# A change to a kernel

A Trainium2 kernel in raw Bass. Each change is traced through the code before it is run; then its result is given, and at the end why.

## The inputs

From the reference program:

~~~python
D_MODEL = 2048
BATCH = 1
SEQ = 512
DEPTH = 1
D_MIX = D_MODEL
W_POOL = D_MIX // 4
W_CONV = D_MIX // 4
W_DSA = D_MIX // 4
W_NSA = D_MIX - W_POOL - W_CONV - W_DSA
HEAD_DIM = 128
POOL_WINDOWS = (2, 4, 8, 16)
N_POOL_GROUPS = len(POOL_WINDOWS)
POOL_GROUP = W_POOL // N_POOL_GROUPS
CONV_WIDTH = 31
DSA_HEADS = W_DSA // HEAD_DIM
IDX_HEADS = 8
IDX_DIM = 64
DSA_TOPK_MAX = 256
NSA_HEADS = W_NSA // HEAD_DIM
NSA_CMP_BLOCK = 32
NSA_CMP_STRIDE = 16
NSA_SEL_BLOCK = 64
NSA_SEL_TOPK = 16
NSA_WINDOW = 512
Q_BLOCK = 128
D_FF = ((8 * D_MODEL + 3 * 256 - 1) // (3 * 256)) * 256
DN_ALPHA = (2 * DEPTH) ** 0.25
DN_BETA = (8 * DEPTH) ** -0.25
ATTN_SCALE = HEAD_DIM ** -0.5
IDX_SCALE = (IDX_HEADS * IDX_DIM) ** -0.5
IN_SIZES = (
    W_POOL,
    W_CONV, W_CONV,
    W_DSA, HEAD_DIM, HEAD_DIM,
    IDX_HEADS * IDX_DIM, IDX_DIM, IDX_HEADS,
    W_NSA,
    HEAD_DIM, HEAD_DIM,
    HEAD_DIM, HEAD_DIM,
    HEAD_DIM, HEAD_DIM,
    NSA_HEADS * 3,
)
def setup_inputs(seed: int = 0) -> dict:
    key = jax.random.key(seed)
    ks = jax.random.split(key, 24)
    L = DEPTH
    def nrm(k, shape, scale):
        return jax.random.normal(k, shape, jnp.float32) * scale
    return {
        'x': nrm(ks[0], (BATCH, SEQ, D_MODEL), 1.0),
        'w_in': nrm(ks[1], (L, D_MODEL, D_IN), D_MODEL ** -0.5),
        'w_out': nrm(ks[2], (L, D_MIX, D_MODEL), D_MIX ** -0.5 * DN_BETA),
        'pool_w': nrm(ks[3], (L, N_POOL_GROUPS, POOL_GROUP, POOL_GROUP), POOL_GROUP ** -0.5),
        'pool_scale': 1.0 + nrm(ks[4], (L, W_POOL), 0.1),
        'conv_w': nrm(ks[5], (L, CONV_WIDTH, W_CONV), CONV_WIDTH ** -0.5),
        'conv_b': nrm(ks[6], (L, W_CONV), 0.02),
        'conv_ln_g': 1.0 + nrm(ks[7], (L, W_CONV), 0.05),
        'conv_ln_b': nrm(ks[8], (L, W_CONV), 0.02),
        'conv_pw_w': nrm(ks[9], (L, W_CONV, W_CONV), W_CONV ** -0.5),
        'conv_pw_b': nrm(ks[10], (L, W_CONV), 0.02),
        'cmp_pos_k': nrm(ks[11], (L, NSA_CMP_BLOCK, HEAD_DIM), 0.1),
        'cmp_pos_v': nrm(ks[12], (L, NSA_CMP_BLOCK, HEAD_DIM), 0.1),
        'cmp_k_w1': nrm(ks[13], (L, NSA_CMP_BLOCK * HEAD_DIM, HEAD_DIM), (NSA_CMP_BLOCK * HEAD_DIM) ** -0.5),
        'cmp_k_w2': nrm(ks[14], (L, HEAD_DIM, HEAD_DIM), HEAD_DIM ** -0.5),
        'cmp_v_w1': nrm(ks[15], (L, NSA_CMP_BLOCK * HEAD_DIM, HEAD_DIM), (NSA_CMP_BLOCK * HEAD_DIM) ** -0.5),
        'cmp_v_w2': nrm(ks[16], (L, HEAD_DIM, HEAD_DIM), HEAD_DIM ** -0.5),
        'ln1_g': 1.0 + nrm(ks[17], (L, D_MODEL), 0.05),
        'ln1_b': nrm(ks[18], (L, D_MODEL), 0.02),
        'ln2_g': 1.0 + nrm(ks[19], (L, D_MODEL), 0.05),
        'ln2_b': nrm(ks[20], (L, D_MODEL), 0.02),
        'w_gate_up': nrm(ks[21], (L, D_MODEL, 2 * D_FF), D_MODEL ** -0.5),
        'w_down': nrm(ks[22], (L, D_FF, D_MODEL), D_FF ** -0.5 * DN_BETA),
    }
def setup_inputs(seed=0):
    import zlib
    import numpy as np
    out = dict(_drawn_inputs(seed))
    spreads = {}
    factors = {'conv_b': 8.0,
     'conv_ln_g': 6.256,
     'conv_ln_b': 24.303,
     'conv_pw_b': 8.0,
     'cmp_pos_k': 8.0,
     'cmp_pos_v': 7.445,
     'cmp_k_w1': 4.116,
     'cmp_k_w2': 4.119,
     'ln1_b': 2.731,
     'ln2_b': 2.875,
     'pool_scale': 3.813}
    for name, (base, spread) in spreads.items():
        noise = np.random.default_rng([zlib.crc32(name.encode()), seed]).standard_normal(out[name].shape)
        drawn = base * np.exp(spread * noise) if base else spread * noise
        out[name] = jnp.asarray(drawn.astype(out[name].dtype))
    for name, factor in factors.items():
        out[name] = (out[name] * factor).astype(out[name].dtype)
    return out
~~~

## The kernel

This version passes the check below. Parts that the changes do not touch are left out, as marked.

~~~python
from contextlib import ExitStack
import numpy as np
import concourse.bass as bass
from concourse import mybir
F32 = mybir.dt.float32
F32R = mybir.dt.float32r
ALU = mybir.AluOpType
ACT = mybir.ActivationFunctionType
AX = mybir.AxisListType
P = 128
SEQ = 512
D_MODEL = 2048
KT = D_MODEL // P
TT = SEQ // P
D_FF = 5632
HEADS = 4
IDX_HEADS, IDX_DIM = 8, 64
TOPK = min(256, SEQ // 4)
CONV_WIDTH = 31
CMP_BLOCK, CMP_STRIDE = 32, 16
N_CMP = (SEQ - CMP_BLOCK) // CMP_STRIDE + 1
ALPHA = 2.0 ** 0.25
LN_EPS = 1e-5
ATTN_SCALE = float(P) ** -0.5
IDX_SCALE = float(IDX_HEADS * IDX_DIM) ** -0.5
SLOPES_DSA = [2.0 ** -(2 * h + 1) for h in range(HEADS)]
SLOPES_NSA = [2.0 ** -(2 * h + 2) for h in range(HEADS)]
MASKED = -1e30
PICKED = -3e38
SLAB = 2048
C_POOL, C_A, C_G, C_DQ, C_IQ, C_IK, C_NQ, C_NG = 0, 512, 1024, 1536, 2304, 2816, 2888, 4168
W_IKW, W_NG = IDX_DIM + IDX_HEADS, 3 * HEADS
N_IDX, N_IKWG, N_CONV, N_POOL, N_QKV = 0, 4, 5, 13, 17
N_IN = 33
N_OUT = 16
FF_CHUNKS = D_FF // P
FF_GROUPS = FF_CHUNKS // 4
S_IQ, S_IKWG, S_CONV, S_SPARE, S_POOL, S_DQ, S_DK, S_DV, S_NQ = 0, 4, 5, 9, 10, 14, 18, 19, 20
S_CK, S_CV, S_SK, S_SV, S_WK, S_WV = 24, 25, 26, 27, 28, 29
N_SLOTS = 30
CONV_OUT = [S_SPARE, S_CONV, S_CONV + 1, S_CONV + 2]
VEC_ROWS = CONV_WIDTH + 5
V_CB, V_LG, V_LB, V_PB, V_PS = range(CONV_WIDTH, VEC_ROWS)
UNITS = [(S_DQ + h, S_DK, S_DV, SLOPES_DSA[h]) for h in range(HEADS)]
for _h in range(HEADS):
    UNITS += [(S_NQ + _h, S_SK, S_SV, SLOPES_NSA[_h]), (S_NQ + _h, S_WK, S_WV, SLOPES_NSA[_h])]
N_UNITS = len(UNITS)
N_TILES = N_UNITS * TT
SLAB_OF = {S_POOL + g: N_POOL + g for g in range(4)}
SLAB_OF.update({S_DQ + s: N_QKV + s for s in range(16)})
T_SLOTS = [S_IQ, S_IQ + 1, S_IQ + 2, S_IQ + 3, S_IKWG, S_CONV + 3]
RING = len(T_SLOTS)
TURN_LAG = RING - 1
WEIGH_LAG = TURN_LAG + 2
OUT_LAG = WEIGH_LAG + 1
LO_LAG = OUT_LAG + 1
X1_BANKS = [0, 1, 2, 3, 6, 7]
SEL_OFF = [None, 0, 2 * P, 5 * P]
MIX_ORDER = [0, 1, 4, 5, 6, 7, 2, 3] + list(range(8, 16))
MIX_BANKS = [4, 5, 6, 7, 4, 5, 6, 7]
def head_of(u):
    return u if u < HEADS else HEADS + (u - HEADS) // 2
def closes_head(u):
    return u < HEADS or (u - HEADS) % 2 == 1
def build(nc, x, w_in, w_out, pool_w, pool_scale, conv_w, conv_b, conv_ln_g, conv_ln_b, conv_pw_w,
          conv_pw_b, cmp_pos_k, cmp_pos_v, cmp_k_w1, cmp_k_w2, cmp_v_w1, cmp_v_w2, ln1_g, ln1_b,
          ln2_g, ln2_b, w_gate_up, w_down, out):
    with ExitStack() as ctx:
        def sb(name, shape, dt=F32, where=ctx):
            return where.enter_context(nc.sbuf_tensor(name, shape, dt))
        def sem(name):
            return ctx.enter_context(nc.semaphore(name))
        psum = ctx.enter_context(nc.psum_tensor("psum", [P, 8, SEQ], F32))
# ... lines 74 to 76 left out
        w_lo = sb("w_lo", [P, 2, SLAB], F32R)
        raw = sb("raw", [P, 2, SLAB])
        stats = sb("stats", [P, TT, 4, 6])
        moments = sb("moments", [P, TT, 2])
        rstd = sb("rstd", [P, TT])
        shift = sb("shift", [P, TT])
        std = sb("std", [P, TT])
        ident = sb("ident", [P, P])
        eps = sb("eps", [P, 1])
        mixing = ExitStack()
        with mixing:
            def sbm(name, shape):
                return sb(name, shape, F32, mixing)
# ... lines 90 to 92 left out
            pt = sbm("pt", [P, 2, 13 * P])
            blk = sbm("blk", [P, 2, CMP_BLOCK * CMP_BLOCK])
            cmp_p = sbm("cmp_p", [P, 16 * N_CMP])
            vecs = sbm("vecs", [P, 4, VEC_ROWS])
            pos = sbm("pos", [P, 2 * CMP_BLOCK])
            iwg = sbm("iwg", [P, TT, W_IKW + W_NG])
            cmp_dist = sbm("cmp_dist", [P, TT * N_CMP])
            cmp_kT = sbm("cmp_kT", [P, N_CMP])
            cmp_h = sbm("cmp_h", [P, 2, N_CMP])
            cmp_v = sbm("cmp_v", [N_CMP, P])
            w2 = sbm("w2", [P, 2, P])
            inv_count = sbm("inv_count", [P, 16])
            top8 = sbm("top8", [P, 8])
            row_max = sbm("row_max", [P, RING])
            neg_max = sbm("neg_max", [P, RING])
            row_sum = sbm("row_sum", [P, RING])
            row_inv = sbm("row_inv", [P, RING])
            cmp_m = sbm("cmp_m", [P, 16])
            cmp_r = sbm("cmp_r", [P, 16])
        feed = ExitStack()
        feed_ctx = ctx.enter_context(feed)
        acc = sb("acc", [P, TT, D_MODEL], F32, feed)
        ln_g = sb("ln_g", [P, D_MODEL], F32, feed)
        ln_b = sb("ln_b", [P, D_MODEL], F32, feed)
        h_hi = sb("h_hi", [P, 4, SEQ], F32R, feed)
        h_lo = sb("h_lo", [P, 4, SEQ], F32R, feed)
        silu_g = sb("silu_g", [P, 2, SEQ], F32, feed)
        hid = sb("hid", [P, 2, SEQ], F32, feed)
        x_nat = proj[:, 0:16, :].rearrange("p (i k) s -> p i (k s)", i=TT)
        vec_nat = sel[0:VEC_ROWS, 0:SEQ]
        pos_nat = sel[0:2 * CMP_BLOCK, SEQ:SEQ + P]
        later = cmp_p[:, 0:P]
        ones = cmp_p[:, P:2 * P]
        ik_high = blk[64:128, 0, 0:SEQ]
        relu_ring = pt[:, :, :].rearrange("p a b -> p (a b)")[:, 0:6 * SEQ].rearrange("p (r s) -> p r s", r=6)
        squares = relu_ring
        rstd_conv = proj[:, S_CONV + 3, :]
        tmp_a, tmp_b = blk[:, 0, 0:SEQ], blk[:, 0, SEQ:2 * SEQ]
        cmp_pT = blk[0:N_CMP, :, :].rearrange("c a b -> c (a b)").rearrange("c (h s) -> c h s", h=HEADS)
        spare_slot = (h_hi[:, :, :].rearrange("p k n -> p (k n)"), h_lo[:, :, :].rearrange("p k n -> p (k n)"))
        late_hi = [act_hi[:, 4 * c:4 * c + 4, :].rearrange("p k n -> p (k n)") for c in range(2)]
        late_lo = [act_lo[:, 4 * c:4 * c + 4, :].rearrange("p k n -> p (k n)") for c in range(2)]
        raw_loaded = [sem(f"raw_loaded{i}") for i in range(2)]
        aux_used = sem("aux_used")
        split_begun = sem("split_begun")
        hi_done = sem("hi_done")
        split_done = sem("split_done")
        slab_done = sem("slab_done")
        x_loaded = [sem(f"x_loaded{i}") for i in range(TT)]
        small_loaded = sem("small_loaded")
        const_ready = sem("const_ready")
        ident_ready = sem("ident_ready")
        xt_done = sem("xt_done")
        xt_hi = sem("xt_hi")
        xt_lo = sem("xt_lo")
        bank_free = [sem(f"bank_free{i}") for i in range(2)]
        vec_t = sem("vec_t")
        vec_ready = sem("vec_ready")
        iwg_t = sem("iwg_t")
        iwg_ready = sem("iwg_ready")
        gates_ready = sem("gates_ready")
        ik_dup = sem("ik_dup")
        logit_done = sem("logit_done")
        relu_done = sem("relu_done")
        relu_used = sem("relu_used")
        sig_ready = sem("sig_ready")
        dve = sem("dve")
        conv_out = sem("conv_out")
        channel_sum = sem("channel_sum")
        mean_done = sem("mean_done")
        centred = sem("centred")
        squared = sem("squared")
        var_done = sem("var_done")
        std_ready = sem("std_ready")
        normed = sem("normed")
        silu_ready = sem("silu_ready")
        pw_done = sem("pw_done")
        pool_in = sem("pool_in")
        pool_done = sem("pool_done")
        v_t = sem("v_t")
        v_nat = sem("v_nat")
        blk_ready = sem("blk_ready")
        cmp1_done = sem("cmp1_done")
        gelu_ready = sem("gelu_ready")
        cmp2_done = sem("cmp2_done")
        cmp_kv = sem("cmp_kv")
        cmp_logit = sem("cmp_logit")
        cmp_shift = sem("cmp_shift")
        cmp_exp = sem("cmp_exp")
        cmp_prob = sem("cmp_prob")
        cmp_t = sem("cmp_t")
        cmp_t_ready = sem("cmp_t_ready")
        qk_done = sem("qk_done")
        scored = sem("scored")
        max_ready = sem("max_ready")
        exp_done = sem("exp_done")
        inv_ready = sem("inv_ready")
        prob_ready = sem("prob_ready")
        tr_done = sem("tr_done")
        pt_ready = sem("pt_ready")
        pv_done = sem("pv_done")
        mix_hi = sem("mix_hi")
        mix_split = sem("mix_split")
        half_loaded = [sem(f"half_loaded{i}") for i in range(2)]
        half_hi = sem("half_hi")
        half_lo = sem("half_lo")
        piece_hi = sem("piece_hi")
        piece_lo = sem("piece_lo")
# ... lines 201 to 227 left out
        N_AUX = 6
        FF0 = N_IN + N_OUT
        TILES0 = 8
        def copied(eng, n):
            eng.wait_ge(bank_free[n % 2], n // 2 + 1)
        def tile_ready(eng, group, slab, i):
            if i < TT - 1:
                eng.wait_ge(tile_done, group * (TT - 1) + (i + 1))
            else:
                eng.wait_ge(slab_done, slab + 1)
        def affine_count(i, half):
            return 1 if half == 0 else i + 2
        def aux_slot(a):
            return (N_IN + a) % 2
        block = ctx.enter_context(nc.Block())
        @block.sync
        def _(sp):
            def load(slot, src, shape_k):
                dst = raw[:, slot, 0:shape_k * (SLAB // shape_k)].rearrange("p (k n) -> p k n", k=shape_k)
                nc.sync.dma_start(dst, src).then_inc(raw_loaded[slot], 16)
            def x_tile(i):
                nc.sync.dma_start(x_nat[:, i, :], x_dram[:, i, :]).then_inc(x_loaded[i], 16)
            x_tile(0)
            x_tile(1)
            for h in range(2):
                dst = raw[:, 0, h * (SLAB // 2):(h + 1) * (SLAB // 2)].rearrange("p (k n) -> p k n", n=P)
                nc.sync.dma_start(dst, win[:, h * (KT // 2):(h + 1) * (KT // 2), C_IQ:C_IQ + P])\
                    .then_inc(half_loaded[h], 16)
# ... lines 256 to 260 left out
            for src, at, n in rows:
                nc.sync.dma_start(sel[at:at + n, 0:SEQ], src).then_inc(small_loaded, 16)
            nc.sync.dma_start(sel[0:CMP_BLOCK, SEQ:SEQ + P], cmp_pos_k[0]).then_inc(small_loaded, 16)
            nc.sync.dma_start(sel[CMP_BLOCK:2 * CMP_BLOCK, SEQ:SEQ + P], cmp_pos_v[0]).then_inc(small_loaded, 16)
            nc.sync.dma_start(w2[:, 0, :], cmp_k_w2[0]).then_inc(small_loaded, 16)
            nc.sync.dma_start(w2[:, 1, :], cmp_v_w2[0]).then_inc(small_loaded, 16)
# ... lines 267 to 269 left out
            sp.wait_ge(split_done, N_IKWG - 1)
            ikwg = raw[:, 0, 0:KT * (W_IKW + W_NG)].rearrange("p (k n) -> p k n", k=KT)
            nc.sync.dma_start(ikwg[:, :, 0:W_IKW], win[:, :, C_IK:C_IK + W_IKW]).then_inc(raw_loaded[0], 16)
            nc.sync.dma_start(ikwg[:, :, W_IKW:], win[:, :, C_NG:C_NG + W_NG]).then_inc(raw_loaded[0], 16)
# ... lines 274 to 278 left out
            def pairs(count, first, column):
                with sp.Fori(0, count) as c:
                    sp.wait_ge(split_done, 2 * c + (first - 1))
                    load(1, win[:, :, bass.ds(c * (2 * P) + column, P)], KT)
                    sp.wait_ge(split_done, 2 * c + first)
                    load(0, win[:, :, bass.ds(c * (2 * P) + (column + P), P)], KT)
# ... lines 285 to 315 left out
            def gate_up(first, chunk):
                for u in range(2):
                    sp.wait_ge(split_done, first + (u - 1))
                    load((u + 1) % 2, wgu[:, :, bass.ds(chunk * P + u * D_FF, P)], KT)
            def down(first, group):
                for n in range(4):
                    sp.wait_ge(split_done, first + (n - 1))
                    load((n + 1) % 2, wdown[:, bass.ds(group * 4, 4), n * SEQ:(n + 1) * SEQ], 4)
# ... lines 324 to 340 left out
            def store(i, ready, blocks):
                sp.wait_ge(y_ready[i], ready)
                cols = slice(blocks[0] * SEQ, (blocks[-1] + 1) * SEQ)
                nc.sync.dma_start(out_dram[:, i, cols], acc[:, i, cols]).then_inc(stored, 16)
# ... lines 345 to 350 left out
        def _(pool):
            nc.gpsimd.memset(ident[:, :], 0.0).then_inc(const_ready, 1)
            pool.wait_ge(const_ready, 1)
            nc.gpsimd.affine_select(out=ident[:, :], in_=ident[:, :], compare_op=ALU.not_equal, fill=1.0,
# ... lines 355 to 379 left out
            nc.gpsimd.iota(dist[:, :], pattern=[[1, SEQ]], base=-(SEQ - P), channel_multiplier=-1,
                           allow_small_or_imprecise_dtypes=True).then_inc(const_ready, 1)
            pool.wait_ge(const_ready, 2)
            nc.gpsimd.affine_select(out=dist[:, :], in_=dist[:, :], compare_op=ALU.is_ge, fill=MASKED,
                                    base=SEQ - P, pattern=[[-1, SEQ]], channel_multiplier=1).then_inc(const_ready, 1)
            nc.gpsimd.iota(cmp_dist[:, :], pattern=[[-P, TT], [CMP_STRIDE, N_CMP]], base=CMP_BLOCK - 1,
                           channel_multiplier=-1, allow_small_or_imprecise_dtypes=True).then_inc(const_ready, 1)
            pool.wait_ge(const_ready, 4)
            nc.gpsimd.affine_select(out=cmp_dist[:, :], in_=cmp_dist[:, :], compare_op=ALU.is_ge, fill=MASKED,
# ... lines 389 to 393 left out
            nc.gpsimd.iota(inv_count[:, :], pattern=[[1, 16]], base=1, channel_multiplier=0,
                           allow_small_or_imprecise_dtypes=True).then_inc(const_ready, 1)
            pool.wait_ge(const_ready, 6)
            nc.gpsimd.affine_select(out=later[:, :], in_=later[:, :], compare_op=ALU.is_ge, fill=MASKED,
# ... lines 398 to 407 left out
            def normalise(g):
                u, i = g // TT, g % TT
                p = proj[:, T_SLOTS[g % RING], 0:(i + 1) * P]
                inv = row_inv[:, g % RING:g % RING + 1]
                pool.wait_ge(inv_ready, g + 1)
                if u < HEADS:
                    ins = nc.gpsimd.tensor_scalar(p, p, inv, 1.0, ALU.mult, ALU.mult)
                else:
                    col = W_IKW + 3 * ((u - HEADS) // 2) + 1 + (u - HEADS) % 2
                    ins = nc.gpsimd.tensor_scalar(p, p, inv, iwg[:, i, col:col + 1], ALU.mult, ALU.mult)
                ins.then_inc(prob_ready, 1)
# ... lines 419 to 439 left out
            def split_pairs(first, end):
                with pool.Fori(first, end) as c:
                    split(1, c * 16 + (odd + 16), 2 * c + N_IN)
                    split(0, c * 16 + (even + 16), 2 * c + (N_IN + 1))
            def apply_gain(i, half):
                pool.wait_ge(xn_ready, affine_count(i, half))
                nc.gpsimd.tensor_tensor(acc[:, i, :], acc[:, i, :], ln_g[:, :], ALU.mult).then_inc(gained_pool, 1)
            def add_bias(i, done):
                if i == 0:
                    pool.wait_ge(gained_pool, 2)
                else:
                    pool.wait_ge(gained, i)
                for h in range(2):
                    cols = slice(h * D_MODEL // 2, (h + 1) * D_MODEL // 2)
                    nc.gpsimd.tensor_tensor(acc[:, i, cols], acc[:, i, cols], ln_b[:, cols], ALU.add)\
                        .then_inc(done[i], 1)
# ... lines 456 to 471 left out
        def _(pe):
            def passes(out_ap, stat_hi, stat_lo, mov_hi, mov_lo, first, last):
                nc.tensor.matmul(out_ap, stat_hi, mov_hi, start=first, stop=False)
                nc.tensor.matmul(out_ap, stat_hi, mov_lo, start=False, stop=False)
                return nc.tensor.matmul(out_ap, stat_lo, mov_hi, start=False, stop=last)
            pe.wait_ge(ident_ready, 1)
            def turn_x(i):
                pe.wait_ge(x_loaded[i], 16)
                for q in range(4):
                    g = 4 * i + q
                    if g >= 6:
                        pe.wait_ge(xt_lo, g - 5)
                    for k in range(4):
                        mm = nc.tensor.transpose(psum[:, 2 + g % 6, k * P:(k + 1) * P],
                                                 x_nat[:, i, (4 * q + k) * P:(4 * q + k + 1) * P], ident[:, :])
                    mm.then_inc(xt_done, 1)
            def feature_slab(bank, slot, ready, m=P):
                pe.wait_ge(split_done, ready)
                for k in range(KT):
                    cols = slice(k * m, (k + 1) * m)
                    mm = passes(psum[0:m, bank, :], w_hi[:, slot, cols], w_lo[:, slot, cols],
                                act_hi[:, k, :], act_lo[:, k, :], k == 0, k == KT - 1)
                return mm
            def proj_slab(n, m=P, free=None):
                parity = n % 2 if isinstance(n, int) else None
                if free is not None:
                    pe.wait_ge(bank_free[parity], free)
                feature_slab(parity, parity, n + 1, m).then_inc(slab_done, 1)
            def proj_pairs(first, count):
                with pe.Fori(0, count) as c:
                    for b in (1, 0):
                        pe.wait_ge(bank_free[b], c + ((first - 1) // 2 + (1 - b)))
                        feature_slab(b, b, 2 * c + (first + 2 - b)).then_inc(slab_done, 1)
# ... lines 505 to 524 left out
            for c in range(4):
                nc.tensor.transpose(psum[:, 7, c * VEC_ROWS:(c + 1) * VEC_ROWS],
                                    sel[0:VEC_ROWS, c * P:(c + 1) * P], ident[0:VEC_ROWS, 0:VEC_ROWS])
            nc.tensor.transpose(psum[:, 7, 4 * VEC_ROWS:4 * VEC_ROWS + 2 * CMP_BLOCK], pos_nat,
                                ident[0:2 * CMP_BLOCK, 0:2 * CMP_BLOCK]).then_inc(vec_t, 1)
            proj_pairs(N_CONV, 2)
            width = W_IKW + W_NG
            copied(pe, N_IKWG)
            for i in range(TT):
                mm = nc.tensor.transpose(psum[:, 6, i * width:(i + 1) * width],
                                         proj[0:width, S_IKWG, i * P:(i + 1) * P], ident[0:width, 0:width])
            mm.then_inc(iwg_t, 1)
            pe.wait_ge(ik_dup, 16)
            for e in range(3 * IDX_HEADS):
# ... lines 539 to 541 left out
                half = slice(64 * (h % 2), 64 * (h % 2) + 64)
                keys = proj[0:64, S_IKWG, 0:(i + 1) * P] if h % 2 == 0 else ik_high[:, 0:(i + 1) * P]
                nc.tensor.matmul(psum[:, 2 + e % 4, 0:(i + 1) * P], proj[half, S_IQ + h // 2, i * P:(i + 1) * P],
                                 keys, start=True, stop=True).then_inc(logit_done, 1)
            proj_pairs(N_CONV + 4, 11)
            pe.wait_ge(channel_sum, 1)
            nc.tensor.matmul(psum[:, 2, :], ones[:, :], tmp_a, start=True, stop=True).then_inc(mean_done, 1)
            proj_pairs(N_CONV + 26, 1)
            pe.wait_ge(channel_sum, 2)
            nc.tensor.matmul(psum[:, 3, :], ones[:, :], squares[:, 0, :], start=True, stop=True).then_inc(var_done, 1)
            for v, slot in enumerate((S_DV, S_SV, S_WV)):
                copied(pe, SLAB_OF[slot])
                for j in range(TT):
                    mm = nc.tensor.transpose(psum[:, 4 + v, j * P:(j + 1) * P], proj[:, slot, j * P:(j + 1) * P],
                                             ident[:, :])
                mm.then_inc(v_t, 1)
            def aux_wait(a):
                slot = aux_slot(a)
                pe.wait_ge(raw_loaded[slot], 16 * (N_IN // 2 + (1 if slot == 0 else 0) + a // 2 + 1))
                return slot
            copied(pe, N_IN - 1)
            copied(pe, N_IN - 2)
            for a in range(4):
                slot, kv = aux_wait(a), a // 2
                pe.wait_ge(blk_ready, 2 * kv + 2)
                for l in range(16):
                    row = 16 * (a % 2) + l
                    mm = nc.tensor.matmul(psum[:, kv, 0:N_CMP], raw[:, slot, l * P:(l + 1) * P],
                                          blk[:, kv, row * CMP_BLOCK:row * CMP_BLOCK + N_CMP],
                                          start=row == 0, stop=row == CMP_BLOCK - 1)
                mm.then_inc(aux_used, 1)
            def mix_product(m):
                bank, chunk = MIX_BANKS[m], MIX_ORDER[m]
                if m >= 4:
                    pe.wait_ge(mix_split, m - 3)
                if chunk < 4:
                    pe.wait_ge(pool_in, chunk + 1)
                    nc.tensor.matmul(psum[:, bank, :], raw[:, pool_slot, chunk * P:(chunk + 1) * P],
                                     proj[:, S_POOL + chunk, :], start=True, stop=True).then_inc(pool_done, 1)
                    return
                for c in range(4):
                    at = c * SEQ + (chunk - 4) * P
                    mm = nc.tensor.matmul(psum[:, bank, :], raw[:, pw_slot, at:at + P], proj[:, CONV_OUT[c], :],
                                          start=c == 0, stop=c == 3)
                mm.then_inc(pw_done, 1)
            def scores(g):
                q, k, _, _ = UNITS[g // TT]
                i = g % TT
                if g >= 2:
                    pe.wait_ge(scored, g - 1)
                nc.tensor.matmul(psum[:, 2 + g % 2, 0:(i + 1) * P], proj[:, q, i * P:(i + 1) * P],
                                 proj[:, k, 0:(i + 1) * P], start=True, stop=True).then_inc(qk_done, 1)
            pool_slot = aux_wait(4)
            pe.wait_ge(v_nat, 3)
            mix_product(0)
            mix_product(1)
            pe.wait_ge(centred, 4)
            pe.wait_ge(std_ready, 1)
            scores(0)
            scores(1)
            pw_slot = aux_wait(5)
            pe.wait_ge(silu_ready, 4)
            mix_product(2)
            pe.wait_ge(gelu_ready, 2)
            nc.tensor.matmul(psum[:, 0, 64:64 + N_CMP], w2[:, 0, :], cmp_h[:, 0, :], start=True, stop=True)
            nc.tensor.matmul(psum[0:N_CMP, 1, P:2 * P], cmp_h[:, 1, :], w2[:, 1, :],
                             start=True, stop=True).then_inc(cmp2_done, 1)
            scores(2)
            scores(3)
            mix_product(3)
            scores(4)
            scores(5)
            mix_product(4)
            pe.wait_ge(cmp_kv, 2)
            for e in range(HEADS * TT):
                h, i = e // TT, e % TT
                mm = nc.tensor.matmul(psum[:, 0, e * N_CMP:(e + 1) * N_CMP],
                                      proj[:, S_NQ + h, i * P:(i + 1) * P], cmp_kT[:, :], start=True, stop=True)
            mm.then_inc(cmp_logit, 1)
            mix_product(5)
            mix_product(6)
            mix_product(7)
            def turn(g):
                i = g % TT
                pe.wait_ge(prob_ready, g + 1)
                if g < 2:
                    pe.wait_ge(mix_split, 6)
                else:
                    pe.wait_ge(pt_ready, g - 1)
                for j in range(i + 1):
                    mm = nc.tensor.transpose(psum[:, 4 + g % 2, j * P:(j + 1) * P],
                                             proj[:, T_SLOTS[g % RING], j * P:(j + 1) * P], ident[:, :])
                mm.then_inc(tr_done, 1)
            def weigh(u):
# ... lines 636 to 645 left out
                if u >= HEADS and closes_head(u):
                    pe.wait_ge(cmp_t_ready, HEADS)
                    mm = nc.tensor.matmul(psum[:, 6 + o % 2, :], cmp_v[:, :], cmp_pT[:, o - HEADS, :],
                                          start=False, stop=True)
                mm.then_inc(pv_done, 1)
            def ring(slab):
                return w_hi[:, slab % 2, :], w_lo[:, slab % 2, :]
            def out_tile(n, part, i, slab):
                toks, out_ap = slice(i * P, (i + 1) * P), psum[:, 4 * (n % 2) + i, :]
                w_h, w_l = slab
                for k in range(4):
                    t, cols = 4 * part + k, slice(k * SEQ, (k + 1) * SEQ)
                    first_mm, last_mm = t == 0, t == KT - 1
                    nc.tensor.matmul(out_ap, act_hi[:, t, toks], w_h[:, cols], start=first_mm, stop=False)
                    nc.tensor.matmul(out_ap, act_lo[:, t, toks], w_h[:, cols], start=False, stop=False)
                    mm = nc.tensor.matmul(out_ap, act_hi[:, t, toks], w_l[:, cols], start=False, stop=last_mm)
                return mm
            for g in range(TURN_LAG, N_TILES + WEIGH_LAG):
# ... lines 664 to 679 left out
                if g == HEADS * TT:
                    pe.wait_ge(cmp_prob, 1)
                    for h in range(HEADS):
                        if h >= 2:
                            pe.wait_ge(cmp_t_ready, h - 1)
                        for i in range(TT):
                            e = h * TT + i
                            mm = nc.tensor.matmul(psum[0:N_CMP, h % 2, i * P:(i + 1) * P],
                                                  cmp_p[:, e * N_CMP:(e + 1) * N_CMP], ident[:, :],
                                                  start=True, stop=True)
                        mm.then_inc(cmp_t, 1)
            for n in range(3):
# ... lines 692 to 712 left out
            def turn_x1(i):
                pe.wait_ge(x1_ready[i], 1)
                for q in range(4):
                    e = 4 * i + q
                    if e >= 6:
                        pe.wait_ge(x1_lo, e - 5)
                    elif e >= 4:
                        pe.wait_ge(tile_added, TILES0 + 12 + (e - 2) + 1)
                    for k in range(4):
                        mm = nc.tensor.transpose(psum[:, X1_BANKS[e % 6], k * P:(k + 1) * P],
                                                 acc[:, i, (4 * q + k) * P:(4 * q + k + 1) * P], ident[:, :])
                    mm.then_inc(x1_t, 1)
# ... lines 725 to 736 left out
            def hidden(j, first, free=None):
                if free is not None:
                    pe.wait_ge(hid_ready, free)
                for u in range(2):
                    feature_slab(4 + 2 * (j % 2) + u, (u + 1) % 2, first + (u + 1)).then_inc(slab_done, 1)
# ... lines 742 to 783 left out
            def token_tile(bank, i, w_h, w_l, ks):
                toks = slice(i * P, (i + 1) * P)
                for k in ks:
                    cols = slice(k * SEQ, (k + 1) * SEQ)
                    out_ap = psum[:, bank, :]
                    nc.tensor.matmul(out_ap, h_hi[:, k, toks], w_h[:, cols], start=k == 0, stop=False)
                    nc.tensor.matmul(out_ap, h_lo[:, k, toks], w_h[:, cols], start=False, stop=False)
                    mm = nc.tensor.matmul(out_ap, h_hi[:, k, toks], w_l[:, cols], start=False, stop=k == 3)
                return mm
# ... lines 793 to 811 left out
        def _(act):
            for i in range(TT):
                for q in range(4):
                    g = 4 * i + q
                    act.wait_ge(xt_done, g + 1)
                    nc.scalar.copy(act_hi[:, 4 * q:4 * q + 4, i * P:(i + 1) * P],
                                   psum[:, 2 + g % 6, :].rearrange("p (k s) -> p k s", k=4)).then_inc(xt_hi, 1)
            def copy_out(n, slot, scale=1.0, rows=P):
                act.wait_ge(slab_done, n + 1)
                nc.scalar.activation(proj[0:rows, slot, :], psum[0:rows, n % 2, :], ACT.Copy,
                                     scale=scale).then_inc(bank_free[n % 2], 1)
            def conv_gate(c):
                n = N_CONV + 2 * c
                act.wait_ge(slab_done, n + 1)
                nc.scalar.activation(proj[:, S_CONV + c, :], psum[:, n % 2, :], ACT.Sigmoid)\
                    .then_inc(bank_free[n % 2], 1)
            for n in range(4):
                copy_out(n, S_IQ + n)
            copy_out(N_IKWG, S_IKWG, rows=W_IKW + W_NG)
            copied(act, N_IKWG)
            nc.scalar.dma_start(ik_high, proj[0:64, S_IKWG, :]).then_inc(ik_dup, 16)
            conv_gate(0)
            conv_gate(1)
            act.wait_ge(iwg_ready, 2)
            nc.scalar.activation(iwg[:, :, W_IKW:], iwg[:, :, W_IKW:], ACT.Sigmoid).then_inc(gates_ready, 1)
            for e in range(3 * IDX_HEADS):
                w = (e // IDX_HEADS + 2) * P
                act.wait_ge(logit_done, e + 1)
                if e >= 6:
                    act.wait_ge(relu_used, e - 5)
                nc.scalar.activation(relu_ring[:, e % 6, 0:w], psum[:, 2 + e % 4, 0:w], ACT.Relu)\
                    .then_inc(relu_done, 1)
# ... lines 844 to 848 left out
                scale = 1.0
                if s < 4:
                    scale = ATTN_SCALE / SLOPES_DSA[s]
                elif 6 <= s < 10:
                    scale = ATTN_SCALE / SLOPES_NSA[s - 6]
                copy_out(N_QKV + s, S_DQ + s, scale)
            for c in range(4):
                act.wait_ge(centred, c + 1)
                nc.scalar.activation(squares[:, c, :], proj[:, CONV_OUT[c], :], ACT.Square).then_inc(squared, 1)
            for s in range(14, 16):
                copy_out(N_QKV + s, S_DQ + s)
            act.wait_ge(var_done, 1)
            act.wait_ge(conv_out, 4)
            nc.scalar.activation(rstd_conv, psum[:, 3, :], ACT.Sqrt, bias=eps[:, :]).then_inc(std_ready, 1)
            for c in range(4):
                act.wait_ge(normed, c + 1)
                nc.scalar.activation(proj[:, CONV_OUT[c], :], proj[:, CONV_OUT[c], :], ACT.Silu,
                                     bias=vecs[:, c, V_LB:V_LB + 1],
                                     scale=vecs[:, c, V_LG:V_LG + 1]).then_inc(silu_ready, 1)
            for v, slot in enumerate((S_DV, S_SV, S_WV)):
                act.wait_ge(v_t, v + 1)
                nc.scalar.copy(proj[:, slot, :], psum[:, 4 + v, :]).then_inc(v_nat, 1)
            for kv in range(2):
                act.wait_ge(aux_used, 2 * kv + 2)
                nc.scalar.activation(cmp_h[:, kv, :], psum[:, kv, 0:N_CMP], ACT.Gelu_apprx_tanh)\
                    .then_inc(gelu_ready, 1)
            def mix_high(m):
                chunk, product = MIX_ORDER[m], psum[:, MIX_BANKS[m], :]
                if chunk < 4:
                    act.wait_ge(pool_done, chunk + 1)
                    nc.scalar.activation(act_hi[:, chunk, :], product, ACT.Copy,
                                         scale=vecs[:, chunk, V_PS:V_PS + 1]).then_inc(mix_hi, 1)
                else:
                    act.wait_ge(pw_done, chunk - 3)
                    nc.scalar.activation(act_hi[:, chunk, :], product, ACT.Identity,
                                         bias=vecs[:, chunk - 4, V_PB:V_PB + 1]).then_inc(mix_hi, 1)
            def exponentials(g):
                u, w = g // TT, (g % TT + 1) * P
                act.wait_ge(max_ready, g + 1)
                nc.scalar.activation(proj[:, T_SLOTS[g % RING], 0:w], proj[:, T_SLOTS[g % RING], 0:w], ACT.Exp,
                                     bias=neg_max[:, g % RING:g % RING + 1], scale=UNITS[u][3],
                                     accum_out=row_sum[:, g % RING:g % RING + 1]).then_inc(exp_done, 1)
            mix_high(0)
            mix_high(1)
            exponentials(0)
            exponentials(1)
            mix_high(2)
            exponentials(2)
            exponentials(3)
            mix_high(3)
            exponentials(4)
            exponentials(5)
            mix_high(4)
            mix_high(5)
            mix_high(6)
            mix_high(7)
            act.wait_ge(cmp_shift, 1)
            for h in range(HEADS):
                cols = slice(h * TT * N_CMP, (h + 1) * TT * N_CMP)
                nc.scalar.activation(cmp_p[:, cols], cmp_p[:, cols], ACT.Exp, scale=SLOPES_NSA[h])\
                    .then_inc(cmp_exp, 1)
            def turned(g):
                u, i = g // TT, g % TT
                act.wait_ge(tr_done, g + 1)
                if i == 0 and u >= 2:
                    act.wait_ge(pv_done, u - 1)
                dst = pt[:, u % 2, :].rearrange("p (b s) -> p b s", s=P)[:, i:i + 3 * i + 1:3, :]
                nc.scalar.copy(dst, psum[:, 4 + g % 2, 0:(i + 1) * P].rearrange("p (b s) -> p b s", s=P))\
                    .then_inc(pt_ready, 1)
            def head_out(u):
                if closes_head(u):
                    o = head_of(u)
                    act.wait_ge(pv_done, u + 1)
                    nc.scalar.copy(act_hi[:, MIX_ORDER[8 + o], :], psum[:, 6 + o % 2, :]).then_inc(mix_hi, 1)
            for g in range(TURN_LAG, N_TILES + OUT_LAG):
                if TURN_LAG <= g < N_TILES + TURN_LAG:
# ... lines 925 to 929 left out
            def deviation(i, half):
                act.wait_ge(var_ready, TT * half + i + 1)
                nc.scalar.activation(std[:, i:i + 1], moments[:, i, 1:2], ACT.Sqrt, bias=eps[:, :])\
                    .then_inc(std_done, 1)
            def normal(i, half):
                act.wait_ge(rstd_ready, TT * half + i + 1)
                nc.scalar.activation(acc[:, i, :], acc[:, i, :], ACT.Identity, bias=shift[:, i:i + 1],
                                     scale=rstd[:, i:i + 1]).then_inc(xn_ready, 1)
            def x1_high(i):
                for q in range(4):
                    e = 4 * i + q
                    act.wait_ge(x1_t, e + 1)
                    nc.scalar.copy(act_hi[:, 4 * q:4 * q + 4, i * P:(i + 1) * P],
                                   psum[:, X1_BANKS[e % 6], :].rearrange("p (k s) -> p k s", k=4)).then_inc(x1_hi, 1)
            deviation(0, 0)
# ... lines 945 to 954 left out
            def gate(j, q, slab):
                act.wait_ge(slab_done, slab + 1)
                if not isinstance(q, int) or q >= 2:
                    act.wait_ge(hid_ready, q - 1)
                nc.scalar.activation(silu_g[:, j % 2, :], psum[:, 4 + 2 * (j % 2), :], ACT.Silu).then_inc(silu_done, 1)
            def hidden_hi(j, q):
                act.wait_ge(hid_ready, q + 1)
                nc.scalar.copy(h_hi[:, j % 4, :], hid[:, j % 2, :]).then_inc(hid_hi, 1)
            gate(0, 0, FF0)
            hidden_hi(0, 0)
            gate(1, 1, FF0 + 2)
            hidden_hi(1, 1)
            with act.Fori(0, FF_GROUPS - 1) as g:
                for j in (2, 3):
                    gate(j, g * 4 + j, g * 12 + (FF0 + 2 * j))
                    hidden_hi(j, g * 4 + j)
                gate(4, g * 4 + 4, g * 12 + (FF0 + 8))
                act.wait_ge(slab_done, g * 12 + (FF0 + 14))
                hidden_hi(4, g * 4 + 4)
                gate(5, g * 4 + 5, g * 12 + (FF0 + 14))
# ... lines 975 to 984 left out
        def _(ve):
            chain = [0]
            def link(ins):
                chain[0] += 1
                ins.then_inc(dve, 1)
                ve.wait_ge(dve, chain[0])
# ... lines 991 to 1004 left out
            def conv_value(c):
                n = N_CONV + 2 * c + 1
                copied(ve, n - 1)
                ve.wait_ge(slab_done, n + 1)
                nc.vector.tensor_tensor(proj[:, S_CONV + c, :], psum[:, n % 2, :], proj[:, S_CONV + c, :],
                                        ALU.mult).then_inc(bank_free[n % 2], 1)
# ... lines 1011 to 1114 left out
            def mix_lo(m, bank, **affine):
                lo, hi = act_lo[:, MIX_ORDER[m], :], act_hi[:, MIX_ORDER[m], :].bitcast(F32)
                ve.wait_ge(mix_hi, m + 1)
                if affine:
                    ins = nc.vector.scalar_tensor_tensor(out=lo, in0=psum[:, bank, :], in1=hi, op1=ALU.subtract,
                                                         **affine)
                else:
                    ins = nc.vector.tensor_tensor(lo, psum[:, bank, :], hi, ALU.subtract)
                ins.then_inc(mix_split, 1)
            def branch_lo(m):
                chunk = MIX_ORDER[m]
                if chunk < 4:
                    mix_lo(m, MIX_BANKS[m], scalar=vecs[:, chunk, V_PS:V_PS + 1], op0=ALU.mult)
                else:
                    mix_lo(m, MIX_BANKS[m], scalar=vecs[:, chunk - 4, V_PB:V_PB + 1], op0=ALU.add)
# ... lines 1130 to 1145 left out
            def inverse(g):
                inv = row_inv[:, g % RING:g % RING + 1]
                ve.wait_ge(exp_done, g + 1)
                link(nc.vector.tensor_scalar(inv, row_sum[:, g % RING:g % RING + 1], 1e-30, None, ALU.max))
                nc.vector.reciprocal(inv, inv).then_inc(inv_ready, 1)
# ... lines 1151 to 1157 left out
            ve.wait_ge(cmp2_done, 1)
            nc.vector.tensor_copy(cmp_kT[:, :], psum[:, 0, 64:64 + N_CMP]).then_inc(cmp_kv, 1)
            nc.vector.tensor_copy(cmp_v[:, :], psum[0:N_CMP, 1, P:2 * P]).then_inc(cmp_kv, 1)
            add_distance(2)
            add_distance(3)
# ... lines 1163 to 1180 left out
            def compressed_probs():
                ve.wait_ge(cmp_exp, HEADS)
                link(nc.vector.tensor_reduce(cmp_r[:, :], rows, AX.X, ALU.add))
                link(nc.vector.tensor_scalar(cmp_r[:, :], cmp_r[:, :], 1e-30, None, ALU.max))
                link(nc.vector.reciprocal(cmp_r[:, :], cmp_r[:, :]))
                gates = iwg[:, :, W_IKW:].rearrange("p i (h b) -> p h i b", b=3)[:, :, :, 0]
                r = cmp_r[:, :].rearrange("p (h i) -> p h i", h=HEADS)
                link(nc.vector.tensor_tensor(r, r, gates, ALU.mult))
                nc.vector.tensor_tensor(rows, rows, cmp_r[:, :].unsqueeze(2).to_broadcast([P, 16, N_CMP]),
                                        ALU.mult).then_inc(cmp_prob, 1)
            ve.wait_ge(gates_ready, 1)
            for g in range(RING, N_TILES + LO_LAG):
# ... lines 1193 to 1202 left out
                if g == HEADS * TT:
                    for h in range(HEADS):
                        ve.wait_ge(cmp_t, h + 1)
                        nc.vector.tensor_copy(cmp_pT[:, h, :], psum[0:N_CMP, h % 2, :]).then_inc(cmp_t_ready, 1)
            def add_out(n, i):
                cols = acc[:, i, n * SEQ:(n + 1) * SEQ]
                tile_ready(ve, n, N_IN + 4 * n + 3, i)
                nc.vector.scalar_tensor_tensor(out=cols, in0=cols, scalar=ALPHA, in1=psum[:, 4 * (n % 2) + i, :],
                                               op0=ALU.mult, op1=ALU.add).then_inc(tile_added, 1)
                ve.wait_ge(tile_added, TILES0 + 4 * n + i + 1)
                link(nc.vector.bn_stats(stats[:, i, n, :], cols))
            def add_down(group, slab, n, i, with_stats=False):
                cols = acc[:, i, n * SEQ:(n + 1) * SEQ]
                tile_ready(ve, group * 4 + (4 + n), slab + n, i)
                nc.vector.tensor_tensor(cols, cols, psum[:, i, :], ALU.add).then_inc(tile_added, 1)
                if with_stats:
                    ve.wait_ge(tile_added, group * 16 + (TILES0 + 16 + 4 * n + i + 1))
                    link(nc.vector.bn_stats(stats[:, i, n, :], cols))
            def moments_of(i):
                nc.vector.bn_aggr(moments[:, i, :], stats[:, i, :, :].rearrange("p n s -> p (n s)"))\
                    .then_inc(var_ready, 1)
            def rstd_of(i, half):
                ve.wait_ge(std_done, TT * half + i + 1)
                link(nc.vector.reciprocal(rstd[:, i:i + 1], std[:, i:i + 1]))
                nc.vector.scalar_tensor_tensor(out=shift[:, i:i + 1], in0=moments[:, i, 0:1], scalar=-1.0,
                                               in1=rstd[:, i:i + 1], op0=ALU.mult, op1=ALU.mult)\
                    .then_inc(rstd_ready, 1)
            def gain(i, half):
                ve.wait_ge(xn_ready, affine_count(i, half))
                nc.vector.tensor_tensor(acc[:, i, :], acc[:, i, :], ln_g[:, :], ALU.mult).then_inc(gained, 1)
            def bias(i, done):
                ve.wait_ge(gained_pool, 1)
                nc.vector.tensor_tensor(acc[:, i, :], acc[:, i, :], ln_b[:, :], ALU.add).then_inc(done[i], 1)
            def centre(i, cols, count):
                ve.wait_ge(var_ready, count)
                y = acc[:, i, cols]
                link(nc.vector.scalar_tensor_tensor(out=y, in0=y, scalar=moments[:, i, 0:1], in1=ln_g[:, cols],
                                                    op0=ALU.subtract, op1=ALU.mult))
            def scale_and_shift(i, cols, count, done):
                ve.wait_ge(rstd_ready, count)
                y = acc[:, i, cols]
                nc.vector.scalar_tensor_tensor(out=y, in0=y, scalar=rstd[:, i:i + 1], in1=ln_b[:, cols],
                                               op0=ALU.mult, op1=ALU.add).then_inc(done[i], 1)
            def x1_split(i):
                for q in range(4):
                    e = 4 * i + q
                    here = (slice(None), slice(4 * q, 4 * q + 4), slice(i * P, (i + 1) * P))
                    ve.wait_ge(x1_hi, e + 1)
                    nc.vector.tensor_tensor(act_lo[here],
                                            psum[:, X1_BANKS[e % 6], :].rearrange("p (k s) -> p k s", k=4),
                                            act_hi[here].bitcast(F32), ALU.subtract).then_inc(x1_lo, 1)
# ... lines 1254 to 1277 left out
            def hidden(j, q, slab):
                ve.wait_ge(slab_done, slab + 1)
                ve.wait_ge(silu_done, q + 1)
                if not isinstance(q, int) or q >= 2:
                    ve.wait_ge(hid_lo, q - 1)
                nc.vector.tensor_tensor(hid[:, j % 2, :], psum[:, 5 + 2 * (j % 2), :], silu_g[:, j % 2, :],
                                        ALU.mult).then_inc(hid_ready, 1)
            def hidden_lo(j, q):
                ve.wait_ge(hid_hi, q + 1)
                nc.vector.tensor_tensor(h_lo[:, j % 4, :], hid[:, j % 2, :], h_hi[:, j % 4, :].bitcast(F32),
                                        ALU.subtract).then_inc(hid_lo, 1)
# ... lines 1289 to 1315 left out
            def add_late(i, n):
                if i < TT - 1:
                    ve.wait_ge(tile_done, finished + 2 * i + (n - 2) + 1)
                else:
                    ve.wait_ge(slab_done, slab + n + 1)
                cols = acc[:, i, n * SEQ:(n + 1) * SEQ]
                nc.vector.tensor_tensor(cols, cols, psum[:, 4 * (n - 2) + i, :], ALU.add).then_inc(tile_added, 1)
                ve.wait_ge(tile_added, added + 2 * i + (n - 2) + 1)
                link(nc.vector.bn_stats(stats[:, i, n, :], cols))
# ... lines 1325 to 1339 left out
_INS = ["x", "w_in", "w_out", "pool_w", "pool_scale", "conv_w", "conv_b", "conv_ln_g", "conv_ln_b",
        "conv_pw_w", "conv_pw_b", "cmp_pos_k", "cmp_pos_v", "cmp_k_w1", "cmp_k_w2", "cmp_v_w1",
        "cmp_v_w2", "ln1_g", "ln1_b", "ln2_g", "ln2_b", "w_gate_up", "w_down"]
def kernel(**inputs):
# ... lines 1344 to 1347 left out
    for name in _INS:
        a = np.ascontiguousarray(inputs[name])
        arrays[f"in_{name}"] = a
        args.append(nc.dram_tensor(f"in_{name}", a.shape, mybir.dt.from_np(a.dtype), kind="ExternalInput").ap())
    out = nc.dram_tensor("out", (1, SEQ, D_MODEL), F32, kind="ExternalOutput").ap()
# ... lines 1353 to 1356 left out
~~~

## The check

Each version is built for the chip and then run in the instruction-level simulator with its race detector on. The run must end, and the outputs must be finite and agree with the reference within bounds. A version can fail by a data race, a semaphore race, a deadlock, NaN or inf, wrong values, a read of memory that it has not written, or a refusal by the build. The simulator fills memory that was never written with NaN and refuses most reads of bytes that still belong to an earlier tile.

## Change 1, to the kernel above

~~~diff
--- before.py
+++ after.py
@@ -128,6 +128,7 @@
         squares = relu_ring
         rstd_conv = proj[:, S_CONV + 3, :]
         tmp_a, tmp_b = blk[:, 0, 0:SEQ], blk[:, 0, SEQ:2 * SEQ]
+        cmp_pre = proj[0:N_CMP, S_IKWG, 0:2 * P]
         cmp_pT = blk[0:N_CMP, :, :].rearrange("c a b -> c (a b)").rearrange("c (h s) -> c h s", h=HEADS)
         spare_slot = (h_hi[:, :, :].rearrange("p k n -> p (k n)"), h_lo[:, :, :].rearrange("p k n -> p (k n)"))
         late_hi = [act_hi[:, 4 * c:4 * c + 4, :].rearrange("p k n -> p (k n)") for c in range(2)]
@@ -173,6 +174,8 @@
         v_nat = sem("v_nat")
         blk_ready = sem("blk_ready")
         cmp1_done = sem("cmp1_done")
+        cmp_pre_ready = sem("cmp_pre_ready")
+        cmp_pre_t = sem("cmp_pre_t")
         gelu_ready = sem("gelu_ready")
         cmp2_done = sem("cmp2_done")
         cmp_kv = sem("cmp_kv")
@@ -566,8 +569,9 @@
                 pe.wait_ge(blk_ready, 2 * kv + 2)
                 for l in range(16):
                     row = 16 * (a % 2) + l
-                    mm = nc.tensor.matmul(psum[:, kv, 0:N_CMP], raw[:, slot, l * P:(l + 1) * P],
+                    mm = nc.tensor.matmul(psum[0:N_CMP, kv, 0:P],
                                           blk[:, kv, row * CMP_BLOCK:row * CMP_BLOCK + N_CMP],
+                                          raw[:, slot, l * P:(l + 1) * P],
                                           start=row == 0, stop=row == CMP_BLOCK - 1)
                 mm.then_inc(aux_used, 1)
             def mix_product(m):
@@ -599,6 +603,12 @@
             pe.wait_ge(std_ready, 1)
             scores(0)
             scores(1)
+            for kv in range(2):
+                pe.wait_ge(cmp_pre_ready, kv + 1)
+                mm = nc.tensor.matmul(psum[:, 0, P + kv * CMP_BLOCK:P + kv * CMP_BLOCK + N_CMP],
+                                      cmp_pre[:, kv * P:(kv + 1) * P], ident[0:N_CMP, 0:N_CMP],
+                                      start=True, stop=True)
+            mm.then_inc(cmp_pre_t, 1)
             pw_slot = aux_wait(5)
             pe.wait_ge(silu_ready, 4)
             mix_product(2)
@@ -870,8 +880,7 @@
                 nc.scalar.copy(proj[:, slot, :], psum[:, 4 + v, :]).then_inc(v_nat, 1)
             for kv in range(2):
                 act.wait_ge(aux_used, 2 * kv + 2)
-                nc.scalar.activation(cmp_h[:, kv, :], psum[:, kv, 0:N_CMP], ACT.Gelu_apprx_tanh)\
-                    .then_inc(gelu_ready, 1)
+                nc.scalar.copy(cmp_pre[:, kv * P:(kv + 1) * P], psum[0:N_CMP, kv, 0:P]).then_inc(cmp_pre_ready, 1)
             def mix_high(m):
                 chunk, product = MIX_ORDER[m], psum[:, MIX_BANKS[m], :]
                 if chunk < 4:
@@ -892,6 +901,10 @@
             mix_high(1)
             exponentials(0)
             exponentials(1)
+            for kv in range(2):
+                act.wait_ge(cmp_pre_t, 1)
+                nc.scalar.activation(cmp_h[:, kv, :], psum[:, 0, P + kv * CMP_BLOCK:P + kv * CMP_BLOCK + N_CMP],
+                                     ACT.Gelu_apprx_tanh).then_inc(gelu_ready, 1)
             mix_high(2)
             exponentials(2)
             exponentials(3)
~~~

### Trace

1. Hunks in order.
 - `cmp_pre = proj[0:N_CMP, S_IKWG, 0:2 * P]`: a new view of slot 4 of `proj`, partitions 0–30, columns 0–255. No new storage.
 - Two new semaphores, `cmp_pre_ready` and `cmp_pre_t`.
 - PE aux loop: stationary and moving operands swap; the output becomes `psum[0:31, kv, 0:128]`, banks 0 and 1.
 - PE after `scores(1)`: two identity matmuls into bank 0, columns 128–158 and 160–190.
 - ACT: Gelu replaced by a copy of the two products into `cmp_pre`.
 - ACT after `exponentials(1)`: Gelu from bank 0 into `cmp_h`.

2. Shapes of the swapped product. N_CMP = (512 − 32)/16 + 1 = 31. Before, raw [128,128] stationary and blk [128,31] moving gave [128,31], which is raw.T @ blk. Now blk is stationary and raw moving, giving blk.T @ raw, shape [31,128], the exact transpose. For a = 0, rows run 0–15; for a = 1, rows 16–31; a = 2, 3 repeat this in bank 1. `start=row == 0` falls only on the first and `stop` on row 31. The blk slice at row 31 is columns 992–1022 of 1024, in bounds. The output is 128 fp32 per partition, inside one bank. Values are unchanged up to rounding.

3. The turn back. The stationary operand `cmp_pre[:, kv*P:(kv+1)*P]` is [31,128], the moving operand `ident[0:31, 0:31]`. The result is cmp_pre.T, [128,31], matching `cmp_h[:, kv, :]`. Both operands start at partition 0 with 31 rows. For kv = 0 the columns are 128–158; for kv = 1, 160–190. No overlap. The Gelu reads the same expressions, so its index agrees with the write. `ident` is awaited by `pe.wait_ge(ident_ready, 1)` at the start of PE.

4. Do the bank 0 flags hurt an open sum? Per the Trainium skill's PSUM page, a first matmul clears the written bits of the whole bank over the quadrants it writes, but leaves data. Bank 0's group closed at a = 1 row 31, before PE reaches this code. The kv = 1 matmul clears bits of kv = 0's columns, but nothing accumulates there again, and the data stays for ACT. The later `psum[:, 0, 64:64 + N_CMP]` product also starts its own group. Harmless.

5. Is any bank touched by two engines at once? ACT's copy kv = 0 reads bank 0 after `aux_used` ≥ 2; PE is then writing bank 1 for a = 2, 3. Copy kv = 1 reads bank 1 after `aux_used` ≥ 4. PE writes bank 0 only after `cmp_pre_ready` ≥ 1, which is the completed read of bank 0, while ACT may still be in bank 1. Its second write waits for 2. Gelu reads bank 0 after `cmp_pre_t` ≥ 1, incremented by the second matmul; PE meanwhile runs `mix_product(2)` in bank 6, then stops at `pe.wait_ge(gelu_ready, 2)` before writing bank 0 columns 64–94 and bank 1. The cmp_logit block writes bank 0 columns 0–495 after `cmp_kv` 2, later still. These accesses are ordered.

6. Who holds slot 4 when ACT writes `cmp_pre`? Earlier readers of what it then holds: the iwg transposes and the logit matmuls on PE, and the ACT-queue DMA to `ik_high`. PE waited `ik_dup` 16 before the logits, so the DMA is complete. The matmuls precede the aux loop in PE order, and the skill's TensorE page states that matmuls start and complete in program order, so `aux_used` 2 covers them; ACT has also awaited `logit_done` up to 24. The slot's last writer before this is ACT's `copy_out(N_IKWG, ...)`, long complete since `copied(act, N_IKWG)`. Nothing stale remains to be read from it.

7. Who takes slot 4 next? `T_SLOTS` = [0,1,2,3,4,8], so slot 4 belongs to tile g = 4, then 10, 16. Tiles 0–3 use slots 0–3 and do not touch it; exponentials(0) and (1) use slots 0 and 1. Tile 4's scores enter slot 4 only via add_distance(4), whose body is left out; it has to consume `scores(4)` from PSUM. PE issues `scores(4)` after the two turn matmuls, after `gelu_ready` 2, and after `mix_product(3)`. Its `qk_done` 5 therefore implies that `cmp_pre` was read. Could vector use slot 4 as scratch in lines 1011–1114 while `cmp_pre` lives? Those lines are left out; the printed views of scratch (`tmp_a`, `tmp_b`, `squares`, `rstd_conv`) lie in blk, pt and slot 8, and the conv outputs in slots 9, 5, 6, 7. No printed access conflicts.

8. New wait cycles? ACT runs v_nat, copies 0 and 1, `mix_high(0)`, `mix_high(1)`, `exponentials(0)`, `exponentials(1)`, then waits `cmp_pre_t`. PE before the turns needs `v_nat` 3, `centred` 4, `std_ready` 1, then `cmp_pre_ready` 2. The copies need `aux_used` 2 and 4, which PE gives before any of these. Mix products 0 and 1 and scores 0 and 1 are issued before the turns, so `mix_high(0/1)` are fed, and `max_ready` 1 and 2 depend on vector. Does vector reach tile 1 without `cmp2_done`? The printed vector order is the `cmp2_done` wait, the cmp_kv copies, then `add_distance(2)`, `add_distance(3)`. Since `scored` counts tiles in order, tiles 0 and 1 come before that wait, in left-out lines.

9. Could vector need mix_high(2) before tile 1? ACT already placed `exponentials(1)` before `mix_high(2)` in the passing version, so such a need would have deadlocked there too. With `max_ready` 2 reached, ACT sees `cmp_pre_t` 1 and raises `gelu_ready` to 2. PE meanwhile waits `silu_ready` 4, raised by ACT before its copies, and aux_wait(5), fed by a load that does not depend on Gelu in any printed line. PE then passes, and `mix_high(2)` follows from `pw_done`. The order closes without a cycle.

10. Counts and legality. `cmp_pre_ready` ends at 2, raised only by ACT; `cmp_pre_t` ends at 1, raised only by PE; `gelu_ready` still reaches 2. Each has one incrementing engine. ACT reads PSUM and writes SBUF fp32, legal. The `cmp_h` readers remain behind `gelu_ready` 2, and the cmp2 operand shapes are unchanged.

11. Weighing: the riskiest access is the reuse of slot 4, closed at its start by `aux_used` after the index logits and at its end by PE order between the turns and `scores(4)`. Transposition, banks and wait order all close. The remaining doubt is a use of slot 4 by vector in left-out lines. A pass is forecast.

Verdict before the run: it passes the check (chance of passing: 91 in 100).

### Result

The version passed the check.

## Why change 1 passed

A near version failed with a data race:

~~~text
PsumBankConflict: PSUM bank conflict (core 0): Activation READ(psum) and the earlier PE WRITE(psum) both use PSUM bank 0, partitions 0-31, and nothing orders them: the earlier instruction is PE instruction #1813 and engine Activation is only synchronized with PE instructions through #1812.
Prior Instruction I-1636 :  PE Matmult wait:S[cmp_pre_ready]>=2 out=[dt.float32@psum_set+160:[[4096, 128], [1, 31]]] in=[dt.float32@ident_set:[[128, 31], [1, 31]], dt.float32@proj_set+2176:[[15360, 31], [1, 128]]] start_tensor_calc=True stop_tensor_calc=True tile_size=(32, 128) tile_position=(0, 0)  update:S[cmp_pre_t]++1
[cut]
~~~

From that version to this one:

~~~diff
--- before.py
+++ after.py
@@ -606,7 +606,8 @@
             for kv in range(2):
                 pe.wait_ge(cmp_pre_ready, kv + 1)
-                nc.tensor.matmul(psum[:, 0, P + kv * CMP_BLOCK:P + kv * CMP_BLOCK + N_CMP],
-                                 cmp_pre[:, kv * P:(kv + 1) * P], ident[0:N_CMP, 0:N_CMP],
-                                 start=True, stop=True).then_inc(cmp_pre_t, 1)
+                mm = nc.tensor.matmul(psum[:, 0, P + kv * CMP_BLOCK:P + kv * CMP_BLOCK + N_CMP],
+                                      cmp_pre[:, kv * P:(kv + 1) * P], ident[0:N_CMP, 0:N_CMP],
+                                      start=True, stop=True)
+            mm.then_inc(cmp_pre_t, 1)
             pw_slot = aux_wait(5)
             pe.wait_ge(silu_ready, 4)
@@ -902,5 +903,5 @@
             exponentials(1)
             for kv in range(2):
-                act.wait_ge(cmp_pre_t, kv + 1)
+                act.wait_ge(cmp_pre_t, 1)
                 nc.scalar.activation(cmp_h[:, kv, :], psum[:, 0, P + kv * CMP_BLOCK:P + kv * CMP_BLOCK + N_CMP],
                                      ACT.Gelu_apprx_tanh).then_inc(gelu_ready, 1)
~~~

The easiest place to break was PSUM bank 0. PE writes both turned products there, columns 128–158 and 160–190, and ACT then reads both for Gelu. The two column ranges are disjoint, but the rule goes by bank and partitions: the message names "PSUM bank 0, partitions 0-31", and the Trainium skill's PSUM page says that a different address in the same bank and quadrant still collides.

What keeps it right is that `mm.then_inc(cmp_pre_t, 1)` stands after the loop, on the second matmul, and ACT waits `act.wait_ge(cmp_pre_t, 1)` before either Gelu. No PE write of the pair can then be in flight while ACT reads. PE's next write to bank 0, at column 64, stands behind `pe.wait_ge(gelu_ready, 2)`.

The near version raised `cmp_pre_t` on each matmul and waited `kv + 1`. Its first Gelu was ordered only after the kv = 0 matmul. The message shows the kv = 1 matmul (output at psum+160, `wait:S[cmp_pre_ready]>=2`) as PE instruction #1813, with ACT synchronized only through #1812, so that matmul and ACT's read of bank 0 had no order. The reading instruction is cut from the message; it is likely the kv = 0 Gelu.

On a chip. No chip run of this version is shown, and a pass in the simulator leaves that open.

The trace in hindsight. The forecast was right. Step 5 decided it: "Gelu reads bank 0 after `cmp_pre_t` ≥ 1, incremented by the second matmul" is exactly the order that the near version lacked. Step 11 nevertheless names slot 4 as riskiest; the near run shows bank 0 as the place that broke. Steps 7 to 9 rested partly on left-out vector lines; the pass settles, for the simulator, the doubts about scratch use of slot 4 and about vector reaching tile 1.

To carry over. When one engine writes several column ranges of one PSUM bank and quadrant and another reads them, check that every one of those writes is ordered with each read, the read waiting for the write or the write for the read, not just the write of the read's own columns.
